# A change to a kernel

A Trainium2 kernel in Tile. Each change is traced through the code before it is run; then its result is given, and at the end why.

## The inputs

From the reference program:

~~~python
D_MODEL = 1024
BATCH = 1
SEQ = 1024
DEPTH = 1
GRID_W = 64
CTX_LEN = 256
EPS = 1e-6
CONV_W = 4
N_BRANCH = 3
S5_WIDTH = D_MODEL // 2
S5_GROUP = 16
S5_GROUPS = S5_WIDTH // S5_GROUP
S5_STATE = 64
M2_HEAD_DIM = 64
M2_INNER = D_MODEL
M2_HEADS = M2_INNER // M2_HEAD_DIM
M2_GROUPS = 4
M2_HPG = M2_HEADS // M2_GROUPS
M2_STATE = 64
M2_CHUNK = 128
M2_CONV_DIM = M2_INNER + 2 * M2_GROUPS * M2_STATE
LRU_WIDTH = D_MODEL // 2
LRU_BLOCKS = 8
LRU_BLOCK = LRU_WIDTH // LRU_BLOCKS
LRU_C = 8.0
N_EXPERTS = 16
CAPACITY = 2
D_EXPERT = D_MODEL
D_IN = S5_WIDTH + M2_INNER + M2_CONV_DIM + 2 * M2_HEADS + 2 * LRU_WIDTH + N_BRANCH * D_MODEL
kernel_name = 'hybrid_s5_ssd_rglru_ecmoe_diffusion'
~~~

The reference program's inputs, by name, type and shape:

~~~text
x: float32 [1, 1024, 1024]
c: float32 [1, 1024]
ctx: float32 [1, 256, 1024]
c_ctx: float32 [1024]
w_mod: float32 [1, 1024, 6144]
b_mod: float32 [1, 6144]
norm1_g: float32 [1, 1024]
norm2_g: float32 [1, 1024]
w_in: float32 [1, 1024, 7200]
s5_lam_re: float32 [1, 2, 32, 64]
s5_lam_im: float32 [1, 2, 32, 64]
s5_log_step: float32 [1, 2, 32]
s5_b_re: float32 [1, 2, 32, 64, 16]
s5_b_im: float32 [1, 2, 32, 64, 16]
s5_c_re: float32 [1, 2, 32, 16, 64]
s5_c_im: float32 [1, 2, 32, 16, 64]
s5_d: float32 [1, 512]
s5_w_glu: float32 [1, 512, 2048]
m2_conv_w: float32 [1, 4, 1536]
m2_conv_b: float32 [1, 1536]
m2_dt_bias: float32 [1, 2, 16]
m2_a_log: float32 [1, 2, 16]
m2_d: float32 [1, 16]
m2_norm_g: float32 [1, 1024]
m2_w_out: float32 [1, 1024, 1024]
lru_conv_w: float32 [1, 4, 512]
lru_conv_b: float32 [1, 512]
lru_w_a: float32 [1, 2, 8, 64, 64]
lru_b_a: float32 [1, 2, 512]
lru_w_x: float32 [1, 2, 8, 64, 64]
lru_b_x: float32 [1, 2, 512]
lru_lam: float32 [1, 2, 512]
lru_w_out: float32 [1, 512, 1024]
w_o: float32 [1, 1024, 1024]
moe_w_router: float32 [1, 1024, 16]
moe_w1: float32 [1, 16, 1024, 1024]
moe_w3: float32 [1, 16, 1024, 1024]
moe_w2: float32 [1, 16, 1024, 1024]
final_norm_g: float32 [1024]
~~~

## The kernel

This version passes the check below. Parts that the changes do not touch are left out, as marked.

~~~python
import math
from contextlib import ExitStack
import concourse.bass as bass
import concourse.tile as tile
from concourse import mybir
from concourse._compat import with_exitstack
F32 = mybir.dt.float32
F32R = mybir.dt.float32r
U32 = mybir.dt.uint32
I32 = mybir.dt.int32
AF = mybir.ActivationFunctionType
ALU = mybir.AluOpType
AX = mybir.AxisListType
PSUM = bass.MemoryType.PSUM
DRAM = bass.MemoryType.DRAM
P = 128
D = 1024
KC = 8
S = 1024
# ... lines 20 to 31 stand in the diff
@with_exitstack
def backbone(ctx: ExitStack, tc: tile.TileContext, I, out, dbg=None, stop=None):
    nc = tc.nc
    V, A, G, T, Y = nc.vector, nc.scalar, nc.gpsimd, nc.tensor, nc.sync
    def emit(name, t, dt=F32):
        if dbg is None:
            return
        shape = tuple(t.shape)
        o = nc.dram_tensor("dbg_" + name, shape, dt, kind="ExternalOutput").ap()
        Y.dma_start(o, t)
        dbg.append("dbg_" + name)
    cp = ctx.enter_context(tc.tile_pool(name="const", bufs=1))
    dr = ctx.enter_context(tc.tile_pool(name="dram", bufs=1, space=DRAM))
    wstack = ctx.enter_context(ExitStack())
    wp = wstack.enter_context(tc.tile_pool(name="wp", bufs=2))
    psstack = ctx.enter_context(ExitStack())
    psp = psstack.enter_context(tc.tile_pool(name="psp", bufs=1, space=PSUM, reuse_waits="tile"))
    bankh = [lambda nm: psp.tile([P, 512], F32, tag="b", name=nm, bufs=5)]
    def bank(name):
        return bankh[0](name)
# ... lines 52 to 55 left out
    G.iota(jp, pattern=[[1, P]], base=0, channel_multiplier=-1, allow_small_or_imprecise_dtypes=True)
    V.tensor_scalar(ident, jp, 0.0, None, op0=ALU.is_equal)
    mle = cp.tile([P, P], F32, name="mle")
    V.tensor_scalar(mle, jp, 0.0, None, op0=ALU.is_ge)
    mge = cp.tile([P, P], F32, name="mge")
    V.tensor_scalar(mge, jp, 0.0, None, op0=ALU.is_le)
# ... lines 62 to 70 left out
    hcp = cstack.enter_context(tc.tile_pool(name="hcp", bufs=1, reuse_waits="tile"))
    hch = hcp.tile([P, KC, SC], F32R, name="hch")
    hcl = hcp.tile([P, KC, SC], F32R, name="hcl")
    pcols = cp.tile([P, P], F32, name="pcols")
    ccols = cp.tile([P, 64], F32, name="ccols")
    with tc.tile_pool(name="pq", bufs=1, reuse_waits="tile") as pq:
        prow = pq.tile([P, P], F32, name="prow")
        PC = {}
        at = 0
        G.memset(prow, 0.0)
        for nm, src, n in (("b_mod", I["b_mod"], 48), ("n1g", I["norm1_g"], 8), ("m2g", I["m2_norm_g"], 8),
                           ("m2cb", I["m2_conv_b"], 12), ("lcb", I["lru_conv_b"], 4), ("s5d", I["s5_d"], 4),
                           ("lba", I["lru_b_a"], 8), ("lbx", I["lru_b_x"], 8), ("llam", I["lru_lam"], 8)):
# ... lines 84 to 94 left out
    def pc(nm, k):
        return pcols[:, PC[nm] + k:PC[nm] + k + 1]
    with tc.tile_pool(name="p0", bufs=1, reuse_waits="tile") as p0:
# ... lines 98 to 100 left out
        scc = cp.tile([P, KC, 2], F32, name="scc")
# ... lines 102 to 132 left out
        pm = bank("pm")
        for j in range(KC):
            wm = p0.tile([P, 2048], F32, tag="wm", name=f"wm{j}", bufs=2)
# ... lines 136 to 138 left out
        mrow = p0.tile([2, 2048], F32, tag="wm", name="mrow", bufs=2)
# ... lines 140 to 157 left out
    if dbg is not None:
        emit("hx", hxh.bitcast(F32)); emit("hxl", hxl.bitcast(F32)); emit("hc", hch.bitcast(F32))
    if stop == "h":
# ... lines 161 to 172 stand in the diff
            T.matmul(ps, wh(k), xh(k), start=(first and k == 0), stop=False)
            T.matmul(ps, wh(k), xl(k), start=False, stop=False)
            T.matmul(ps, wl(k), xh(k), start=False, stop=(last and k == nk - 1))
    def proj(col, m, joint, nm, evac):
        hi, lo = load_w(I["w_in"], 7200, col, m, KC, nm)
        chunks = [(0, 512, hxh, hxl, 0), (512, 512, hxh, hxl, 512)]
        if joint:
            chunks.append((1024, 256, hch, hcl, 0))
# ... lines 181 to 187 stand in the diff
    xbcd = [dr.tile([P, ST], F32, name=f"xbcd{t}") for t in range(12)]
    dt = cp.tile([P, 320], F32, name="dt")
    dtb = cp.tile([32, 1], F32, name="dtb")
    Y.dma_start(dtb, dap(I["m2_dt_bias"], 0, [[1, 32], [1, 1]]))
    with tc.tile_pool(name="p1", bufs=1, reuse_waits="tile") as p1:
# ... lines 193 to 195 left out
        for e, nm in enumerate(("s5_lam_re", "s5_lam_im")):
            ln = p1.tile([32, 2, 64], F32, tag="ln", name=f"ln{e}", bufs=2)
# ... lines 198 to 207 left out
        V.tensor_scalar(a8, arai, 8.0, None, op0=ALU.mult)
# ... lines 209 to 229 left out
        V.tensor_scalar(par[:, 0:1], par[:, 1:2], -1.0, 1.0, op0=ALU.mult, op1=ALU.add)
        def sincos(ang, tmp, co, si):
            V.tensor_scalar(tmp, ang, INV_2PI, MAGIC, op0=ALU.mult, op1=ALU.add)
# ... lines 233 to 248 stand in the diff
            nb = nA[:, None, :].to_broadcast(shp)
            V.tensor_mul(ang, arai[:, 1, :, None].to_broadcast(shp), nb)
            V.tensor_mul(mag, arai[:, 0, :, None].to_broadcast(shp), nb)
            A.activation(mag, mag, AF.Exp)
            sincos(ang, tmp, pw[:, 0], pw[:, 1])
            V.tensor_mul(pw[:, 0], pw[:, 0], mag)
            V.tensor_mul(pw[:, 1], pw[:, 1], mag)
            den = q5("den", 256).rearrange("p (a g) -> p a g", a=8)
            lr, li = lam[:, 0], lam[:, 1]
            br, bi = pw[:, 0, :, 17], pw[:, 1, :, 17]
            V.tensor_mul(den[:, 0], lr, lr)
            V.tensor_mul(den[:, 1], li, li)
            V.tensor_add(den[:, 0], den[:, 0], den[:, 1])
            V.reciprocal(den[:, 0], den[:, 0])
# ... lines 263 to 265 left out
            V.tensor_add(den[:, 2], den[:, 2], den[:, 3])
            V.tensor_mul(den[:, 6], den[:, 2], den[:, 0])
            V.tensor_mul(den[:, 2], bi, lr)
# ... lines 269 to 275 stand in the diff
                    Y.dma_start(Bn[e][64 * d:64 * d + 64], dap(I[nm], 32768 * d, [[16, 64], [1024, 32], [1, 16]]))
            cr = den[:, 6, :, None].to_broadcast([P, 32, 16])
            ci = den[:, 7, :, None].to_broadcast([P, 32, 16])
            tb2 = q5("tb2", 512).rearrange("p (g i) -> p g i", i=16)
            V.tensor_mul(cB[:, 0], Bn[0], cr)
            V.tensor_mul(tb2, Bn[1], ci)
            V.tensor_sub(cB[:, 0], cB[:, 0], tb2)
# ... lines 283 to 293 stand in the diff
        Cv = Cn.rearrange("p e (g o) -> p e g o", o=16)
        ud = [dr.tile([P, 8, 160], F32, name=f"ud{c}") for c in range(4)]
        yd = [dr.tile([P, 8, P], F32, name=f"yd{c}") for c in range(4)]
        ush = {}
        def u_proj(ctile):
            u = p1.tile([P, 8, 160], F32, tag="ush", name=f"ush{ctile}", bufs=2)
            ush[ctile] = u
            def ev(ps, t0, n):
                if t0 < S:
                    h = t0 // 512
                    A.copy(u[:, :, 32 + h:160:2], ps.rearrange("p (t w) -> p t w", w=64))
                else:
                    A.copy(u[:, :, 0:32], ps[:, :n].rearrange("p (c t) -> p t c", t=8))
# ... lines 307 to 322 stand in the diff
            V.tensor_mul(mc, a8[:, 0, gsl, None].to_broadcast([P, 4, 32]), nJ[:, None, 0:32].to_broadcast([P, 4, 32]))
# ... lines 324 to 330 stand in the diff
            G.memset(rho[0:64, :, 0:1], 0.0)
            G.memset(rho[64:128, :, 127:128], 0.0)
            sh4 = [P, 4, 8, 16]
            pr = pw[:, 0, gsl, 9:17, None].to_broadcast(sh4)
            pi = pw[:, 1, gsl, 9:17, None].to_broadcast(sh4)
            br = cB[:, 0, gsl, None, :].to_broadcast(sh4)
            bi = cB[:, 1, gsl, None, :].to_broadcast(sh4)
# ... lines 338 to 350 stand in the diff
                    T.transpose(tb[:, g * P:(g + 1) * P], PT[e][:, g * P:(g + 1) * P], ident)
                A.copy(Pm[:, e], tb.rearrange("p (g c) -> p g c", g=4))
            shg = [P, 4, 9, 16]
            gr = pw[:, 0, gsl, 0:9, None].to_broadcast(shg)
# ... lines 355 to 375 stand in the diff
                        T.matmul(kb[r, e * 144:e * 144 + 144], lh(slice(64, 128), q), Gt[64:128, q, g, :], start=(q == 0), stop=(q == 1))
            rsb = p1.tile([64, 240], F32, tag="rsb", name=f"rsb{hb}", bufs=2)
            for e in range(2):
                for o, src in ((slice(0, 112), kb[0:64, e * 144 + 32:e * 144 + 144]), (slice(112, 240), kf[0:64, e * 128:e * 128 + 128]),
                               (slice(112, 128), kb[0:64, e * 144:e * 144 + 16])):
                    if e == 0 and o.stop != 128:
                        V.tensor_scalar(rsb[:, o], src, par[:, 0:1], None, op0=ALU.mult)
# ... lines 383 to 391 stand in the diff
                Y.dma_start(U[16 * s:16 * s + 16, 0:640].rearrange("i (g c) -> i g c", g=4),
                            dap(ud[ctile], (half * 64 * 8 + s) * 160, [[1280, 16], [16 * 1280, 4], [1, 160]]))
# ... lines 394 to 418 left out
            tw = t5("wt")
# ... lines 420 to 432 left out
            E2 = [t5("ea"), t5("eb")]
            V.tensor_mul(v3(E2[0]), v3(W[0]), cx_)
            V.tensor_mul(v3(tw), v3(W[1]), sx_)
# ... lines 436 to 442 stand in the diff
                T.matmul(yp[:, g, :], Gt[:, 0, g, 16:144], v3(E2[0])[:, g, :], start=False, stop=False)
                T.matmul(yp[:, g, :], Gt[:, 1, g, 16:144], v3(E2[1])[:, g, :], start=False, stop=True)
            ys = p1.tile([P, 4, P], F32, tag="ys", name=f"ys{hb}", bufs=1)
            A.copy(ys, yp)
            for s in range(8):
                Y.dma_start(dap(yd[ctile], (half * 64 * 8 + s) * P, [[8 * P, 16], [16 * 8 * P, 4], [1, P]]), ys[16 * s:16 * s + 16])
            if half == 1:
                yl = p1.tile([P, 8, P], F32, tag="ac", name=f"yl{ctile}", bufs=2)
                Y.dma_start(yl, yd[ctile])
                V.scalar_tensor_tensor(yl, ush[ctile][:, :, 32:160], pc("s5d", ctile), yl, op0=ALU.mult, op1=ALU.add)
                yn = p1.tile([P, S], F32, tag="ac", name=f"yn{ctile}", bufs=2)
# ... lines 454 to 460 stand in the diff
            def ev(ps, t0, n):
                o = 2 + t0 if t0 < S else 1029
                A.copy(xp[:, o:o + n], ps[:, :n])
            proj(col, P, True, nm, ev)
            ac = p1.tile([P, 1283], F32, tag="ac", name="ac_" + nm, bufs=2)
            A.activation(ac, xp[:, 0:1283], AF.Identity, bias=bias, scale=wcol(0))
            for k in range(1, 4):
                V.scalar_tensor_tensor(ac, xp[:, k:k + 1283], wcol(k), ac, op0=ALU.mult, op1=ALU.add)
            if func is not None:
# ... lines 470 to 488 stand in the diff
        proj(OFF_DT, 32, True, "dt", dt_ev)
        pd = bank("pd")
# ... lines 491 to 496 left out
    def softplus(x, n, pool, nm):
        t = [pool.tile([P, n], F32, tag=f"sp{q}", name=f"sp{q}_{nm}", bufs=1) for q in range(3)]
        A.activation(t[0], x, AF.Abs)
        A.activation(t[0], t[0], AF.Exp, scale=-1.0)
        V.tensor_scalar(t[1], t[0], 2.0, None, op0=ALU.add)
        V.reciprocal(t[1], t[1])
        V.tensor_mul(t[0], t[0], t[1])
        V.tensor_mul(t[1], t[0], t[0])
        V.tensor_scalar(t[2], t[1], 1.0 / 15.0, None, op0=ALU.mult)
        for q in (13, 11, 9, 7, 5, 3):
            V.scalar_tensor_tensor(t[2], t[2], 1.0 / q, t[1], op0=ALU.add, op1=ALU.mult)
        V.scalar_tensor_tensor(t[2], t[2], 1.0, t[0], op0=ALU.add, op1=ALU.mult)
# ... lines 509 to 563 stand in the diff
        arow = p2.tile([P, 32], F32, name="arow")
        Y.dma_start(arow, dap(I["m2_a_log"], 0, [[0, P], [1, 32]]))
        A.activation(arow, arow, AF.Exp)
        la = p2.tile(n3, F32, name="la")
# ... lines 568 to 583 left out
        V.tensor_scalar(dtd, dtd, 0.0, None, op0=ALU.min)
# ... lines 585 to 589 left out
        V.tensor_scalar(dout, dout, 0.0, None, op0=ALU.min)
# ... lines 591 to 596 left out
        for e, src in enumerate((XA, dout)):
# ... lines 598 to 606 left out
        for hh in range(2):
# ... lines 608 to 611 left out
        def ssd_group(g):
            xq = []
# ... lines 614 to 620 left out
            Cd = p2.tile([P, S], F32, tag="Cd", name=f"Cd{g}", bufs=1)
# ... lines 622 to 624 left out
            for c in (8, 9, 0, 7, 1, 6, 2, 5, 3, 4):
                tb = bank(f"xtt{g}{c}")
                for t in range(2):
# ... lines 628 to 633 stand in the diff
            for k in range(9):
                st = bank(f"st{g}{k}")
# ... lines 636 to 649 left out
            for c in range(8):
                q0 = c * P
                rowb = p2.tile([P, 2, 4, P], F32, tag="rowb", name=f"rowb{g}{c}", bufs=2)
                dec = p2.tile([P, 4, P], F32, tag="dec", name=f"dec{g}{c}", bufs=2)
# ... lines 654 to 662 left out
                for d in range(2):
                    for h in range(4):
                        V.tensor_scalar(rowb[:, d, h], rowb[:, d, h], XA[:, c, d, 4 * g + h:4 * g + h + 1], 0.0, op0=ALU.subtract, op1=ALU.min)
                A.activation(rowb, rowb, AF.Exp)
# ... lines 667 to 673 stand in the diff
                    for hh in range(2):
                        h = 2 * t + hh
# ... lines 676 to 680 left out
                if c % 4 == 3:
                    for t in range(2):
# ... lines 683 to 693 stand in the diff
                else:
# ... lines 695 to 703 stand in the diff
            T.matmul(pr_, ones, ssum[:, h * 512:(h + 1) * 512], start=True, stop=True)
            sl = rbc[:, h * 512:(h + 1) * 512]
            V.tensor_scalar(sl, pr_, 1.0 / D, EPS, op0=ALU.mult, op1=ALU.add)
        A.activation(rbc, rbc, AF.Sqrt)
# ... lines 708 to 745 stand in the diff
                for q, (wh, wl) in enumerate(ws):
                    ps = bank(f"bo{nm}{d}{h}{q}")
                    mm3(ps, lambda k: wh[:, k, :], lambda k: wl[:, k, :], lambda k: hi[k][:, sl], lambda k: lo[k][:, sl], n)
# ... lines 749 to 790 stand in the diff
    h2d = dr.tile([S, D], F32, name="h2d")
    rp = ctx.enter_context(tc.tile_pool(name="rp", bufs=1, reuse_waits="tile"))
# ... lines 793 to 801 left out
        return v[:, 2:3]
    with tc.tile_pool(name="p4", bufs=1, reuse_waits="tile") as p4:
# ... lines 804 to 817 stand in the diff
            t = p4.tile([P, D], F32, name="bc_" + nm)
            Y.dma_start(t, dap(modd, r * D, [[0, P], [1, D]]))
# ... lines 820 to 825 left out
        for i in range(8):
# ... lines 827 to 829 left out
            for n in range(2):
                ps = pbank(f"wo{i}{n}")
                sl = slice(n * 512, (n + 1) * 512)
                mm3(ps, lambda k: ms[k][0][:, i * P:(i + 1) * P], lambda k: ms[k][1][:, i * P:(i + 1) * P],
                    lambda k: wo[k][0][:, sl], lambda k: wo[k][1][:, sl], KC)
                V.tensor_mul(xr[:, sl], ps, bc["m2"][:, sl])
            V.tensor_add(xr, xr, xi)
            Y.dma_start(accd[i * P:(i + 1) * P, :], xr)
            v = p4.tile([P, 5], F32, tag="v4", name=f"v4{i}", bufs=2)
# ... lines 839 to 860 left out
            lt = bank(f"lt{i}")
# ... lines 862 to 870 left out
    for r in range(16):
        sl = slice(8 * r, 8 * r + 8)
# ... lines 873 to 879 left out
    T.transpose(pi_[:, 16:32], wts, ident[:16, :16])
    V.tensor_copy(idx, pi_[:, 0:16])
# ... lines 882 to 894 stand in the diff
            A.copy(a, raw)
            (G if j % 4 == 3 else V).tensor_sub(b, raw, a.bitcast(F32))
# ... lines 897 to 909 left out
        def mm_e(pss, X, src, e, nm):
            for j in range(KC):
                a, b = wload(src, e, j, nm)
                for n in range(2):
                    sl = slice(n * 512, (n + 1) * 512)
# ... lines 915 to 932 left out
        def stage_b(e, hid):
            X = tsplit(hid, f"h{e}")
            py = [psp5.tile([P, 512], F32, tag="py", name=f"py_{e}{n}", bufs=2) for n in range(2)]
            mm_e(py, X, I["moe_w2"], e, "w2")
            ys = p5.tile([P, D], F32, tag="ysm", name=f"ysm{e}", bufs=2)
            for n in range(2):
                sl = slice(n * 512, (n + 1) * 512)
# ... lines 940 to 943 left out
        psp5 = tc.alloc_tile_pool(name="psp5", bufs=1, space=PSUM, reuse_waits="tile")
        bankh[0] = lambda nm: psp5.tile([P, 512], F32, tag="tb", name=nm, bufs=2)
        prev = None
        for e in range(16):
            hid = stage_a(e)
            if prev is not None:
                stage_b(*prev)
            prev = (e, hid)
# ... lines 952 to 958 stand in the diff
            A.activation(o, t, AF.Square, accum_out=v[:, 4:5])
            rs = rstd_of(v[:, 4:5], v)
# ... lines 961 to 963 left out
def build(inputs, dbg=None, stop=None):
# ... lines 965 to 967 left out
    arrays, I = {}, {}
    for name in _INS:
        a = np.ascontiguousarray(inputs[name])
        arrays[f"in_{name}_dram"] = a
        I[name] = nc.dram_tensor(f"in_{name}_dram", a.shape, mybir.dt.from_np(a.dtype), kind="ExternalInput").ap()
    out = nc.dram_tensor("out_0_dram", (1, S, D), F32, kind="ExternalOutput").ap()
    with tile.TileContext(nc) as tc:
        backbone(tc, I, out, dbg=dbg, stop=stop)
# ... lines 976 to 981 left out
~~~

## The check

Each version is built for the chip and then run in the instruction-level simulator with its race detector on. The run must end, and the outputs must be finite and agree with the reference within bounds. A version can fail by a data race, a semaphore race, a deadlock, NaN or inf, wrong values, a read of memory that it has not written, or a refusal by the build. The simulator fills memory that was never written with NaN and refuses most reads of bytes that still belong to an earlier tile. Tile gives a tile its slot at its first write; tiles of one tag take their slots in the order in which the code first writes them, while other ready work may be reordered; a deadlock over slots is found when the kernel is built.

## Change 1, to the kernel above

~~~diff
--- before.py
+++ after.py
@@ -20,12 +20,15 @@
 SC = 256
 ST = S + SC
 EPS = 1e-6
+WPRI = 1500
+T5B = 7
+ERAW = 26
+S5B = {"Pm": 1, "Gt": 2, "co": 1, "si": 1, "rho": 1, "M": 2}
 TWO_PI = 2.0 * math.pi
 INV_2PI = 1.0 / TWO_PI
 MAGIC = 1.5 * 2.0 ** 23
 RC1 = 6.28125
-RC2 = 0.0019350051879882812
-RC3 = TWO_PI - RC1 - RC2
+RC2 = TWO_PI - RC1
 OFF_U, OFF_Z, OFF_XBC, OFF_DT, OFF_XL, OFF_GL, OFF_G = 0, 512, 1536, 3072, 3104, 3616, 4128
 def dap(t, off, dims):
     return bass.AP(tensor=t.tensor, offset=t.offset + off, ap=[list(d) for d in dims])
@@ -161,12 +164,13 @@
         cstack.close(); hstack.close()
         return
     def load_w(src, ld, col, m, nk, nm):
-        raw = wp.tile([P, nk, m], F32, tag="raw", name="raw_" + nm, bufs=3)
-        Y.dma_start(raw, dap(src, col, [[ld, P], [P * ld, nk], [1, m]]))
-        hi = wp.tile([P, nk, m], F32R, tag="whi", name="whi_" + nm, bufs=2)
-        lo = wp.tile([P, nk, m], F32R, tag="wlo", name="wlo_" + nm, bufs=2)
-        A.copy(hi, raw)
-        V.tensor_sub(lo, raw, hi.bitcast(F32))
+        with tc.high_priority(offset=WPRI):
+            raw = wp.tile([P, nk, m], F32, tag="raw", name="raw_" + nm, bufs=3)
+            Y.dma_start(raw, dap(src, col, [[ld, P], [P * ld, nk], [1, m]]))
+            hi = wp.tile([P, nk, m], F32R, tag="whi", name="whi_" + nm, bufs=2)
+            lo = wp.tile([P, nk, m], F32R, tag="wlo", name="wlo_" + nm, bufs=2)
+            A.copy(hi, raw)
+            V.tensor_sub(lo, raw, hi.bitcast(F32))
         return hi, lo
     def mm3(ps, wh, wl, xh, xl, nk, first=True, last=True):
         for k in range(nk):
@@ -181,7 +185,8 @@
         for (t0, n, xh, xl, s0) in chunks:
             ps = pbank(f"pj_{nm}_{t0}")
             mm3(ps[:m, :n], lambda k: hi[:, k, :], lambda k: lo[:, k, :], lambda k: xh[:, k, s0:s0 + n], lambda k: xl[:, k, s0:s0 + n], KC)
-            evac(ps, t0, n)
+            with tc.high_priority(offset=WPRI):
+                evac(ps, t0, n)
     s5_dram = dr.tile([4, P, S], F32, name="s5_dram")
     xcd = [dr.tile([P, ST], F32, name=f"xcd{t}") for t in range(4)]
     gld = [dr.tile([P, S], F32, name=f"gld{t}") for t in range(4)]
@@ -233,16 +238,15 @@
             V.tensor_scalar(tmp, tmp, MAGIC, None, op0=ALU.subtract)
             V.scalar_tensor_tensor(ang, tmp, -RC1, ang, op0=ALU.mult, op1=ALU.add)
             V.scalar_tensor_tensor(ang, tmp, -RC2, ang, op0=ALU.mult, op1=ALU.add)
-            V.scalar_tensor_tensor(ang, tmp, -RC3, ang, op0=ALU.mult, op1=ALU.add)
             V.tensor_scalar(ang, ang, -math.pi, math.pi, op0=ALU.max, op1=ALU.min)
             A.activation(si, ang, AF.Sin)
             A.activation(tmp, ang, AF.Sin, scale=0.5)
             A.activation(tmp, tmp, AF.Square)
             V.tensor_scalar(co, tmp, -2.0, 1.0, op0=ALU.mult, op1=ALU.add)
         pw = p1.tile([P, 2, 32, NT], F32, name="pw")
-        with tc.tile_pool(name="p1a", bufs=1, reuse_waits="tile") as p1a:
+        if True:
             shp = [P, 32, NT]
-            q5 = lambda nm, n: p1.tile([P, 640], F32, tag="t5", name=nm, bufs=7)[:, 0:n]
+            q5 = lambda nm, n: p1.tile([P, 640], F32, tag="t5", name=nm, bufs=T5B)[:, 0:n]
             ang = q5("ang", 32 * NT).rearrange("p (g b) -> p g b", b=NT)
             mag = q5("mag", 32 * NT).rearrange("p (g b) -> p g b", b=NT)
             tmp = q5("tmp", 32 * NT).rearrange("p (g b) -> p g b", b=NT)
@@ -269,7 +273,7 @@
             V.tensor_mul(den[:, 3], den[:, 1], li)
             V.tensor_sub(den[:, 2], den[:, 2], den[:, 3])
             V.tensor_mul(den[:, 7], den[:, 2], den[:, 0])
-            cB = p1.tile([P, 2, 32, 16], F32, name="cB")
+            cB = p1.tile([P, 3, 32, 16], F32, name="cB")
             Bn = [q5(f"Bn{e}", 512).rearrange("p (g i) -> p g i", i=16) for e in range(2)]
             for e, nm in enumerate(("s5_b_re", "s5_b_im")):
                 for d in range(2):
@@ -283,11 +287,12 @@
             V.tensor_mul(cB[:, 1], Bn[1], cr)
             V.tensor_mul(tb2, Bn[0], ci)
             V.tensor_add(cB[:, 1], cB[:, 1], tb2)
+            V.tensor_scalar(cB[:, 2], cB[:, 1], -1.0, None, op0=ALU.mult)
             Cn = p1.tile([P, 2, 512], F32, name="Cn")
             for e, nm in enumerate(("s5_c_re", "s5_c_im")):
                 cb_ = bank(f"cb{e}")
                 for b in range(4):
-                    ct_ = p1a.tile([P, 2, 64], F32, tag="cld", name=f"cld{e}{b}", bufs=2)
+                    ct_ = p1.tile([P, 2, 64], F32, tag="ln", name=f"cld{e}{b}", bufs=2)
                     Y.dma_start(ct_, dap(I[nm], b * P * 64, [[64, P], [32768, 2], [1, 64]]))
                     T.transpose(cb_[:, b * P:(b + 1) * P], ct_.rearrange("r d p -> r (d p)"), ident)
                 V.tensor_copy(Cn[:, e], cb_)
@@ -307,16 +312,17 @@
             proj(OFF_U + ctile * P, P, True, f"u{ctile}", ev)
             Y.dma_start(ud[ctile], u)
         rd = [dr.tile([64, 240], F32, name=f"rd{h}") for h in range(8)]
-        def s5_block(hb):
+        st5 = {}
+        def s5_tab(hb):
             ctile, half = divmod(hb, 2)
             g0 = 4 * hb
             gsl = slice(g0, g0 + 4)
-            t5 = lambda nm, n=640: p1.tile([P, n], F32, tag="t5", name=f"{nm}{hb}", bufs=7)
+            t5 = lambda nm, n=640: p1.tile([P, n], F32, tag="t5", name=f"{nm}{hb}", bufs=T5B)
             sh3 = [P, 4, 160]
             ang = t5("ra").rearrange("p (g c) -> p g c", g=4)
             tmp = t5("rt").rearrange("p (g c) -> p g c", g=4)
-            co = p1.tile(sh3, F32, tag="co", name=f"co{hb}", bufs=1)
-            si = p1.tile(sh3, F32, tag="si", name=f"si{hb}", bufs=1)
+            co = p1.tile(sh3, F32, tag="co", name=f"co{hb}", bufs=S5B["co"])
+            si = p1.tile(sh3, F32, tag="si", name=f"si{hb}", bufs=S5B["si"])
             V.tensor_mul(ang, a8[:, 1, gsl, None].to_broadcast(sh3), nJ[:, None, :].to_broadcast(sh3))
             sincos(ang, tmp, co, si)
             mc = p1.tile([P, 4, 32], F32, tag="mc", name=f"mc{hb}", bufs=1)
@@ -324,7 +330,7 @@
             A.activation(mc, mc, AF.Exp)
             V.tensor_mul(co[:, :, 0:32], co[:, :, 0:32], mc)
             V.tensor_mul(si[:, :, 0:32], si[:, :, 0:32], mc)
-            rho = p1.tile([P, 4, P], F32, tag="rho", name=f"rho{hb}", bufs=1)
+            rho = p1.tile([P, 4, P], F32, tag="rho", name=f"rho{hb}", bufs=S5B["rho"])
             r8 = p1.tile([P, 4], F32, tag="r8", name=f"r8{hb}", bufs=2)
             A.activation(r8, a8[:, 0, gsl], AF.Exp)
             A.copy(rho, r8[:, :, None].to_broadcast([P, 4, P]))
@@ -338,13 +344,13 @@
             v4 = lambda t: t[:, 0:512].rearrange("p (g s i) -> p g s i", g=4, s=8)
             PT = [t5("pta"), t5("ptb")]
             tm = t5("ptt")
-            V.tensor_mul(v4(PT[0]), pr, br)
-            V.tensor_mul(v4(tm), pi, bi)
-            V.tensor_sub(v4(PT[0]), v4(PT[0]), v4(tm))
-            V.tensor_mul(v4(PT[1]), pr, bi)
-            V.tensor_mul(v4(tm), pi, br)
-            V.tensor_add(v4(PT[1]), v4(PT[1]), v4(tm))
-            Pm = p1.tile([P, 2, 4, P], F32, tag="Pm", name=f"Pm{hb}", bufs=1)
+            G.tensor_mul(v4(PT[0]), pr, br)
+            G.tensor_mul(v4(tm), pi, bi)
+            G.tensor_sub(v4(PT[0]), v4(PT[0]), v4(tm))
+            G.tensor_mul(v4(PT[1]), pr, bi)
+            G.tensor_mul(v4(tm), pi, br)
+            G.tensor_add(v4(PT[1]), v4(PT[1]), v4(tm))
+            Pm = p1.tile([P, 2, 4, P], F32, tag="Pm", name=f"Pm{hb}", bufs=S5B["Pm"])
             for e in range(2):
                 tb = bank(f"ptb{hb}_{e}")
                 for g in range(4):
@@ -355,21 +361,21 @@
             gi = pw[:, 1, gsl, 0:9, None].to_broadcast(shg)
             c_r = Cv[:, 0, gsl, None, :].to_broadcast(shg)
             c_i = Cv[:, 1, gsl, None, :].to_broadcast(shg)
-            Gt = p1.tile([P, 2, 4, 144], F32, tag="Gt", name=f"Gt{hb}", bufs=1)
+            Gt = p1.tile([P, 2, 4, 144], F32, tag="Gt", name=f"Gt{hb}", bufs=S5B["Gt"])
             vg = lambda t: t.rearrange("p g (b o) -> p g b o", b=9)
             tg = t5("gtt")[:, 0:576].rearrange("p (g c) -> p g c", g=4)
-            V.tensor_mul(vg(Gt[:, 0]), c_r, gr)
-            V.tensor_mul(vg(tg), c_i, gi)
-            V.tensor_sub(Gt[:, 0], Gt[:, 0], tg)
-            V.tensor_mul(vg(Gt[:, 1]), c_r, gi)
-            V.tensor_mul(vg(tg), c_i, gr)
-            V.scalar_tensor_tensor(Gt[:, 1], Gt[:, 1], -1.0, tg, op0=ALU.mult, op1=ALU.subtract)
+            G.tensor_mul(vg(Gt[:, 0]), c_r, gr)
+            G.tensor_mul(vg(tg), c_i, gi)
+            G.tensor_sub(Gt[:, 0], Gt[:, 0], tg)
+            G.tensor_mul(vg(Gt[:, 1]), c_r, gi)
+            G.tensor_mul(vg(tg), c_i, gr)
+            G.tensor_add(Gt[:, 1], Gt[:, 1], tg)
             kf = bank(f"kf{hb}")
             kb = bank(f"kb{hb}")
             for jj in range(2):
                 for e in range(2):
                     g = 2 * jj + e
-                    lh = lambda h, q: cB[h, q, g0 + 2 * jj:g0 + 2 * jj + 2, :].rearrange("p g i -> p (g i)")
+                    lh = lambda h, q: cB[h, 2 * q, g0 + 2 * jj:g0 + 2 * jj + 2, :].rearrange("p g i -> p (g i)")
                     r = slice(32 * jj, 32 * jj + 32)
                     for q in range(2):
                         T.matmul(kf[r, e * 128:e * 128 + 128], lh(slice(0, 64), q), Gt[0:64, q, g, 0:128], start=(q == 0), stop=(q == 1))
@@ -383,9 +389,14 @@
                     else:
                         V.scalar_tensor_tensor(rsb[:, o], src, par[:, e:e + 1], rsb[:, o], op0=ALU.mult, op1=ALU.add)
             Y.dma_start(rd[hb], rsb)
-            M = p1.tile([P, 4, P], F32, tag="M", name=f"M{hb}", bufs=1)
+            M = p1.tile([P, 4, P], F32, tag="M", name=f"M{hb}", bufs=S5B["M"])
             for s in range(8):
                 Y.dma_start(M[16 * s:16 * s + 16], dap(rd[hb], (7 - s) * 16, [[240, 16], [16 * 240, 4], [1, P]]))
+            st5[hb] = (co, si, rho, Pm, Gt, M)
+        def s5_dat(hb):
+            ctile, half = divmod(hb, 2)
+            t5 = lambda nm, n=640: p1.tile([P, n], F32, tag="t5", name=f"{nm}{hb}", bufs=T5B)
+            co, si, rho, Pm, Gt, M = st5.pop(hb)
             U = p1.tile([P, 641], F32, tag="U", name=f"U{hb}", bufs=2)
             G.memset(U[:, 640:641], 0.0)
             for s in range(8):
@@ -436,7 +447,7 @@
             V.tensor_sub(E2[0][:, 0:512], E2[0][:, 0:512], tw[:, 0:512])
             V.tensor_mul(v3(E2[1]), v3(W[0]), sx_)
             V.tensor_mul(v3(tw), v3(W[1]), cx_)
-            V.tensor_add(E2[1][:, 0:512], E2[1][:, 0:512], tw[:, 0:512])
+            V.scalar_tensor_tensor(E2[1][:, 0:512], E2[1][:, 0:512], -1.0, tw[:, 0:512], op0=ALU.mult, op1=ALU.subtract)
             yp = bank(f"yp{hb}").rearrange("p (g c) -> p g c", g=4)
             for g in range(4):
                 T.matmul(yp[:, g, :], M[:, g, :], U[:, g * 160 + 32:g * 160 + 160], start=True, stop=False)
@@ -454,7 +465,7 @@
                 A.activation(yn.rearrange("p (h t w) -> p t w h", h=2, t=8), yl.rearrange("p t (w h) -> p t w h", h=2), AF.Gelu_apprx_tanh)
                 Y.dma_start(s5_dram[ctile], yn)
         def conv_proj(col, wcol, bias, nm, func, dst):
-            xp = p1.tile([P, 1286], F32, tag="xp", name="xp_" + nm, bufs=2)
+            xp = p1.tile([P, 1286], F32, tag="xp", name="xp_" + nm, bufs=1)
             G.memset(xp[:, 0:2], 0.0)
             G.memset(xp[:, 1026:1029], 0.0)
             G.memset(xp[:, 1285:1286], 0.0)
@@ -470,19 +481,31 @@
                 A.activation(ac, ac, func)
             Y.dma_start(dst[:, 0:S], ac[:, 0:S])
             Y.dma_start(dst[:, S:ST], ac[:, 1027:1283])
+        def xl_task(t):
+            conv_proj(OFF_XL + t * P, lambda k: ccols[:, 48 + 4 * k + t:49 + 4 * k + t], pc("lcb", t), f"xl{t}", None, xcd[t])
+        def gl_task(t):
+            def ev(ps, t0, n):
+                gt = p1.tile([P, 512], F32, tag="ys", name=f"gt{t}_{t0}", bufs=1)
+                A.activation(gt, ps, AF.Gelu_apprx_tanh)
+                Y.dma_start(gld[t][:, t0:t0 + n], gt)
+            proj(OFF_GL + t * P, P, False, f"gl{t}", ev)
+        def xb_task(t):
+            conv_proj(OFF_XBC + t * P, lambda k: ccols[:, 12 * k + t:12 * k + t + 1], pc("m2cb", t), f"xb{t}", AF.Silu, xbcd[t])
+        tasks = [lambda t=t: xb_task(t) for t in (8, 10, 0, 1, 2, 3, 9, 11, 4, 5, 6, 7)]
+        tasks += [lambda t=t: xl_task(t) for t in range(4)] + [lambda t=t: gl_task(t) for t in range(4)]
+        s5_tab(0)
         for ctile in range(4):
             u_proj(ctile)
         for hb in range(8):
-            s5_block(hb)
-        for t in range(4):
-            conv_proj(OFF_XL + t * P, lambda k, t=t: ccols[:, 48 + 4 * k + t:49 + 4 * k + t], pc("lcb", t), f"xl{t}", None, xcd[t])
-            def ev(ps, t0, n, t=t):
-                gt = p1.tile([P, 512], F32, tag="gt", name=f"gt{t}_{t0}", bufs=1)
-                A.activation(gt, ps, AF.Gelu_apprx_tanh)
-                Y.dma_start(gld[t][:, t0:t0 + n], gt)
-            proj(OFF_GL + t * P, P, False, f"gl{t}", ev)
-        for t in (8, 10, 0, 1, 2, 3, 9, 11, 4, 5, 6, 7):
-            conv_proj(OFF_XBC + t * P, lambda k, t=t: ccols[:, 12 * k + t:12 * k + t + 1], pc("m2cb", t), f"xb{t}", AF.Silu, xbcd[t])
+            if hb < 7:
+                s5_tab(hb + 1)
+            s5_dat(hb)
+            n = 3 if hb < 4 else 2
+            for _ in range(n):
+                if tasks:
+                    tasks.pop(0)()
+        for t in tasks:
+            t()
         dtT = p1.tile([32, ST], F32, tag="ac", name="dtT", bufs=2)
         def dt_ev(ps, t0, n):
             A.activation(dtT[:, t0:t0 + n], ps[:32, :n], AF.Identity, bias=dtb)
@@ -509,55 +532,11 @@
         V.tensor_scalar(t[1], x, 0.0, None, op0=ALU.max)
         V.scalar_tensor_tensor(x, t[2], 2.0, t[1], op0=ALU.mult, op1=ALU.add)
     lru_dram = dr.tile([4, P, S], F32, name="lru_dram")
+    modd = dr.tile([4, D], F32, name="modd")
     m2_dram = dr.tile([8, P, S], F32, name="m2_dram")
     rowsd = dr.tile([2, 32, S], F32, name="rowsd")
     rbd = dr.tile([1, S], F32, name="rbd")
     with tc.tile_pool(name="p2", bufs=1, reuse_waits="tile") as p2:
-        lsp = p2.tile([P, 8], F32, name="lsp")
-        V.tensor_scalar(lsp, pcols[:, PC["llam"]:PC["llam"] + 8], -1.0, None, op0=ALU.mult)
-        softplus(lsp, 8, p2, "l")
-        lsc = p2.tile([P, 2, 8], F32, name="lsc")
-        V.tensor_scalar(lsc[:, 0], lsp, -8.0, None, op0=ALU.mult)
-        V.tensor_scalar(lsc[:, 1], lsp, 8.0, None, op0=ALU.mult)
-        SQE = math.sqrt(EPS)
-        def lru_tile(t):
-            lt = lambda nm, b=1: p2.tile([P, ST], F32, tag=nm, name=f"{nm}{t}", bufs=b)
-            xc = lt("lxc")
-            Y.dma_start(xc, xcd[t])
-            lw = p2.tile([P, 2, 2, P], F32, tag="lw", name=f"lw{t}", bufs=1)
-            G.memset(lw, 0.0)
-            for e, nm in enumerate(("lru_w_a", "lru_w_x")):
-                for hh in range(2):
-                    Y.dma_start(lw[64 * hh:64 * hh + 64, e, :, 64 * hh:64 * hh + 64],
-                                dap(I[nm], (2 * t + hh) * 4096, [[64, 64], [8 * 4096, 2], [1, 64]]))
-            hs = None
-            for d in range(2):
-                r, ig = lt("lr"), lt("li")
-                for e, (dst, bn) in enumerate(((r, "lba"), (ig, "lbx"))):
-                    for (t0, n) in ((0, 512), (512, 512), (1024, 256)):
-                        ps = bank(f"lps{t}{d}{e}{t0}")
-                        T.matmul(ps[:, :n], lw[:, e, d, :], xc[:, t0:t0 + n], start=True, stop=True)
-                        A.activation(dst[:, t0:t0 + n], ps[:, :n], AF.Sigmoid, bias=pc(bn, 4 * d + t))
-                a, q = lt("la"), lt("lq")
-                A.activation(a, r, AF.Exp, scale=lsc[:, 0, 4 * d + t:4 * d + t + 1])
-                A.activation(r, r, AF.Tanh, scale=lsc[:, 1, 4 * d + t:4 * d + t + 1])
-                V.tensor_mul(q, a, a)
-                V.scalar_tensor_tensor(q, q, 1.0, r, op0=ALU.add, op1=ALU.mult)
-                A.activation(q, q, AF.Sqrt)
-                V.tensor_mul(ig, ig, xc)
-                V.scalar_tensor_tensor(ig, q, SQE, ig, op0=ALU.max, op1=ALU.mult)
-                if d == 0:
-                    V.tensor_tensor_scan(q[:, S:ST], a[:, S:ST], ig[:, S:ST], 0.0, op0=ALU.mult, op1=ALU.add)
-                    hs = p2.tile([P, S], F32, tag="lh", name=f"lh{t}", bufs=1)
-                    V.tensor_tensor_scan(hs, a[:, 0:S], ig[:, 0:S], q[:, ST - 1:ST], op0=ALU.mult, op1=ALU.add)
-                else:
-                    V.tensor_tensor_scan(q[:, S:ST][:, ::-1], a[:, S:ST][:, ::-1], ig[:, S:ST][:, ::-1], 0.0, op0=ALU.mult, op1=ALU.add)
-                    V.tensor_tensor_scan(q[:, 0:S][:, ::-1], a[:, 0:S][:, ::-1], ig[:, 0:S][:, ::-1], q[:, S:S + 1], op0=ALU.mult, op1=ALU.add)
-                    V.tensor_add(hs, hs, q[:, 0:S])
-                    gl = a[:, 0:S]
-                    Y.dma_start(gl, gld[t])
-                    V.tensor_mul(hs, hs, gl)
-                    Y.dma_start(lru_dram[t], hs)
         n3 = [P, 10, 2, 16]
         softplus(dt, 320, p2, "d")
         dtv = dt.rearrange("p (c d h) -> p c d h", c=10, d=2)
@@ -628,6 +607,9 @@
                     T.transpose(tb[:, t * P:(t + 1) * P], xq[t][:, c * P:(c + 1) * P], ident)
                 T.transpose(tb[:, 256:320], Bc[:, c * P:(c + 1) * P], ident[:64, :64])
                 A.copy(xt[:, c], tb[:, 0:320])
+            zs = [p2.tile([P, S], F32, tag="zs", name=f"zs{g}{t}", bufs=2) for t in range(2)]
+            for t in range(2):
+                proj(OFF_Z + (2 * g + t) * P, P, False, f"z{g}{t}", lambda ps, t0, n, t=t: A.activation(zs[t][:, t0:t0 + n], ps, AF.Silu))
             Ent = p2.tile([P, 8, 256], F32, tag="Ent", name=f"Ent{g}", bufs=1)
             Sp = None
             v4 = lambda t: t.rearrange("p (h e) -> p h e", h=4)
@@ -667,7 +649,7 @@
                 for d in range(2):
                     for h in range(4):
                         V.scalar_tensor_tensor(rowb[:, d, h], rowb[:, d, h], dtv[:, c, d, 4 * g + h:4 * g + h + 1], CB[:, d], op0=ALU.mult, op1=ALU.mult)
-                V.tensor_mul(dec, dec, Cd[:, None, q0:q0 + P].to_broadcast([P, 4, P]))
+                G.tensor_mul(dec, dec, Cd[:, None, q0:q0 + P].to_broadcast([P, 4, P]))
                 if c % 4 == 0:
                     yps = [bank(f"yps{g}{c}{t}") for t in range(2)]
                 for t in range(2):
@@ -683,11 +665,7 @@
                         sl = xq[t][:, (c // 4) * 512:(c // 4 + 1) * 512]
                         V.scalar_tensor_tensor(sl, sl, Dc[:, 2 * g + t:2 * g + t + 1], yps[t], op0=ALU.mult, op1=ALU.add)
             for t in range(2):
-                def ev(ps, t0, n, t=t):
-                    zs = p2.tile([P, 512], F32, tag="zs", name=f"zs{g}{t}{t0}", bufs=1)
-                    A.activation(zs, ps, AF.Silu)
-                    V.tensor_mul(xq[t][:, t0:t0 + n], xq[t][:, t0:t0 + n], zs)
-                proj(OFF_Z + (2 * g + t) * P, P, False, f"z{g}{t}", ev)
+                V.tensor_mul(xq[t][:, 0:S], xq[t][:, 0:S], zs[t])
                 Y.dma_start(m2_dram[2 * g + t], xq[t][:, 0:S])
                 if g == 0 and t == 0:
                     A.activation(ssum, xq[t][:, 0:S], AF.Square)
@@ -695,9 +673,23 @@
                     sq = p2.tile([P, S], F32, tag="sq", name=f"sq{g}{t}", bufs=1)
                     A.activation(sq, xq[t][:, 0:S], AF.Square)
                     G.tensor_add(ssum, ssum, sq)
+        for half in range(2):
+            pm = bank(f"pm2_{half}")
+            for j in range(KC):
+                for q in range(2):
+                    wm = p2.tile([P, 1024], F32, tag="wm2", name=f"wm{half}{j}{q}", bufs=2)
+                    Y.dma_start(wm, dap(I["w_mod"], j * 6 * D + 2 * D + half * 2 * D + q * D, [[KC * 6 * D, P], [1, 1024]]))
+                    for n in range(2):
+                        r = 32 * (2 * q + n)
+                        T.matmul(pm[r:r + 1, :], scc[:, j, 0:1], wm[:, n * 512:(n + 1) * 512], start=(j == 0), stop=(j == KC - 1))
+            for n in range(4):
+                mr = p2.tile([P, 512], F32, tag="mr", name=f"mr{half}{n}", bufs=1)
+                r = slice(32 * n, 32 * n + 1)
+                Y.dma_start(mr[r], dap(I["b_mod"], 2 * D + half * 2 * D + n * 512, [[1, 1], [1, 512]]))
+                V.tensor_add(mr[r], mr[r], pm[r, :])
+                Y.dma_start(dap(modd, half * 2 * D + n * 512, [[1, 1], [1, 512]]), mr[r])
         for g in range(4):
             ssd_group(g)
-            lru_tile(g)
         rbc = p2.tile([P, S], F32, tag="sq", name="rbc", bufs=1)
         for h in range(2):
             pr_ = bank(f"rb{h}")
@@ -708,38 +700,38 @@
         V.reciprocal(rbc, rbc)
         Y.dma_start(rbd, rbc[0:1, :])
     if dbg is not None:
-        emit("lru", lru_dram); emit("m2", m2_dram); emit("rbc", rbd)
+        emit("m2", m2_dram); emit("rbc", rbd)
     if stop == "p2":
         hstack.close()
         return
-    p3s = ExitStack()
-    p3 = p3s.enter_context(tc.tile_pool(name="p3", bufs=1, reuse_waits="tile"))
-    merged = [p3.tile([P, S], F32, name=f"mg{k}") for k in range(KC)]
-    rbc = p3.tile([P, S], F32, name="rbc3")
-    Y.dma_start(rbc, dap(rbd, 0, [[0, P], [1, S]]))
-    def load_y(src, n, scale=None):
+    mgd = [dr.tile([KC, P, S], F32, name=f"mgd{i}") for i in range(2)]
+    mstack = ExitStack()
+    def load_y(pool, src, n, scale=None):
         hi, lo = [], []
         for k in range(n):
-            raw = p3.tile([P, S], F32, tag="yraw", name="yraw", bufs=1)
+            raw = pool.tile([P, S], F32, tag="yraw", name="yraw", bufs=2)
             Y.dma_start(raw, src[k])
             if scale is not None:
                 V.tensor_scalar(raw, raw, scale(k), None, op0=ALU.mult)
-            a = p3.tile([P, S], F32R, tag="yhl", name="yhi", bufs=16)
-            b = p3.tile([P, S], F32R, tag="yhl", name="ylo", bufs=16)
+            a = pool.tile([P, S], F32R, name=f"yhi{k}")
+            b = pool.tile([P, S], F32R, name=f"ylo{k}")
             A.copy(a, raw)
             V.tensor_sub(b, raw, a.bitcast(F32))
             hi.append(a)
             lo.append(b)
         return hi, lo
-    def sigm(ps, nm):
-        t = p3.tile([P, 512], F32, tag="sg", name=nm, bufs=3)
+    def sigm(pool, ps, nm):
+        t = pool.tile([P, 512], F32, tag="sg", name=nm, bufs=3)
         A.activation(t, ps, AF.Sigmoid)
         return t
-    def branch(src, n, w, wcols, gate, nm, scale=None):
-        hi, lo = load_y(src, n, scale)
+    def branch(pool, src, n, w, wcols, gate, nm, prev, done, scale=None, rbc=None):
+        hi, lo = load_y(pool, src, n, scale)
         for d in range(KC):
             ws = [load_w(w, wcols, c0 + d * P, P, n, f"{nm}{d}_{c0}") for c0 in range(0, wcols, D)]
             gw = load_w(I["w_in"], 7200, OFF_G + gate * D + d * P, P, KC, f"{nm}g{d}")
+            mg = pool.tile([P, S], F32, tag="mg", name=f"mg{nm}{d}", bufs=2)
+            if prev is not None:
+                Y.dma_start(mg, prev[d])
             for h in range(2):
                 sl = slice(h * 512, (h + 1) * 512)
                 po = []
@@ -749,42 +741,85 @@
                     po.append(ps)
                 pg = pbank(f"bg{nm}{d}{h}")
                 mm3(pg, lambda k: gw[0][:, k, :], lambda k: gw[1][:, k, :], lambda k: hxh[:, k, sl], lambda k: hxl[:, k, sl], KC)
-                sg = sigm(pg, "sgg")
-                if len(po) == 2:
-                    s2 = sigm(po[1], "sgl")
-                    V.tensor_mul(s2, s2, po[0])
-                    V.tensor_mul(merged[d][:, sl], s2, sg)
+                with tc.high_priority(offset=WPRI):
+                    sg = sigm(pool, pg, "sgg")
+                    if len(po) == 2:
+                        s2 = sigm(pool, po[1], "sgl")
+                        V.tensor_mul(s2, s2, po[0])
+                        V.tensor_mul(mg[:, sl], s2, sg)
+                    else:
+                        if rbc is not None:
+                            G.tensor_mul(sg, sg, rbc[:, sl])
+                        V.tensor_mul(sg, sg, po[0])
+                        V.tensor_add(mg[:, sl], mg[:, sl], sg)
+            done(d, mg)
+    with tc.tile_pool(name="p3a", bufs=1, reuse_waits="tile") as p3a:
+        lsp = p3a.tile([P, 8], F32, name="lsp")
+        V.tensor_scalar(lsp, pcols[:, PC["llam"]:PC["llam"] + 8], -1.0, None, op0=ALU.mult)
+        softplus(lsp, 8, p3a, "l")
+        lsc = p3a.tile([P, 2, 8], F32, name="lsc")
+        V.tensor_scalar(lsc[:, 0], lsp, -8.0, None, op0=ALU.mult)
+        V.tensor_scalar(lsc[:, 1], lsp, 8.0, None, op0=ALU.mult)
+        SQE = math.sqrt(EPS)
+        def lru_tile(t):
+            lt = lambda nm, b=1: p3a.tile([P, ST], F32, tag=nm, name=f"{nm}{t}", bufs=b)
+            xc = lt("lxc")
+            Y.dma_start(xc, xcd[t])
+            lw = p3a.tile([P, 2, 2, P], F32, tag="lw", name=f"lw{t}", bufs=1)
+            G.memset(lw, 0.0)
+            for e, nm in enumerate(("lru_w_a", "lru_w_x")):
+                for hh in range(2):
+                    Y.dma_start(lw[64 * hh:64 * hh + 64, e, :, 64 * hh:64 * hh + 64],
+                                dap(I[nm], (2 * t + hh) * 4096, [[64, 64], [8 * 4096, 2], [1, 64]]))
+            hs = None
+            for d in range(2):
+                r, ig = lt("lr"), lt("li")
+                for e, (dst, bn) in enumerate(((r, "lba"), (ig, "lbx"))):
+                    for (t0, n) in ((0, 512), (512, 512), (1024, 256)):
+                        ps = bank(f"lps{t}{d}{e}{t0}")
+                        T.matmul(ps[:, :n], lw[:, e, d, :], xc[:, t0:t0 + n], start=True, stop=True)
+                        A.activation(dst[:, t0:t0 + n], ps[:, :n], AF.Sigmoid, bias=pc(bn, 4 * d + t))
+                a, q = lt("la"), lt("lq")
+                A.activation(a, r, AF.Exp, scale=lsc[:, 0, 4 * d + t:4 * d + t + 1])
+                A.activation(r, r, AF.Tanh, scale=lsc[:, 1, 4 * d + t:4 * d + t + 1])
+                V.tensor_mul(q, a, a)
+                V.scalar_tensor_tensor(q, q, 1.0, r, op0=ALU.add, op1=ALU.mult)
+                A.activation(q, q, AF.Sqrt)
+                V.tensor_mul(ig, ig, xc)
+                V.scalar_tensor_tensor(ig, q, SQE, ig, op0=ALU.max, op1=ALU.mult)
+                if d == 0:
+                    V.tensor_tensor_scan(q[:, S:ST], a[:, S:ST], ig[:, S:ST], 0.0, op0=ALU.mult, op1=ALU.add)
+                    hs = p3a.tile([P, S], F32, tag="lh", name=f"lh{t}", bufs=1)
+                    V.tensor_tensor_scan(hs, a[:, 0:S], ig[:, 0:S], q[:, ST - 1:ST], op0=ALU.mult, op1=ALU.add)
                 else:
-                    if nm == "m":
-                        G.tensor_mul(sg, sg, rbc[:, sl])
-                    V.tensor_mul(sg, sg, po[0])
-                    V.tensor_add(merged[d][:, sl], merged[d][:, sl], sg)
-    branch(s5_dram, 4, I["s5_w_glu"], 2 * D, 0, "s")
-    branch(lru_dram, 4, I["lru_w_out"], D, 2, "l")
-    branch(m2_dram, 8, I["m2_w_out"], D, 1, "m", scale=lambda k: pc("m2g", k))
+                    V.tensor_tensor_scan(q[:, S:ST][:, ::-1], a[:, S:ST][:, ::-1], ig[:, S:ST][:, ::-1], 0.0, op0=ALU.mult, op1=ALU.add)
+                    V.tensor_tensor_scan(q[:, 0:S][:, ::-1], a[:, 0:S][:, ::-1], ig[:, 0:S][:, ::-1], q[:, S:S + 1], op0=ALU.mult, op1=ALU.add)
+                    V.tensor_add(hs, hs, q[:, 0:S])
+                    gl = a[:, 0:S]
+                    Y.dma_start(gl, gld[t])
+                    V.tensor_mul(hs, hs, gl)
+                    Y.dma_start(lru_dram[t], hs)
+        for t in range(4):
+            lru_tile(t)
+        branch(p3a, s5_dram, 4, I["s5_w_glu"], 2 * D, 0, "s", None, lambda d, mg: Y.dma_start(mgd[0][d], mg))
     if dbg is not None:
-        for k in range(KC):
-            emit(f"merged{k}", merged[k])
-    modd = dr.tile([4, D], F32, name="modd")
-    for half in range(2):
-        pm = bank(f"pm2_{half}")
-        for j in range(KC):
-            for q in range(2):
-                wm = p3.tile([P, 1024], F32, tag="yraw", name=f"wm{half}{j}{q}", bufs=1)
-                Y.dma_start(wm, dap(I["w_mod"], j * 6 * D + 2 * D + half * 2 * D + q * D, [[KC * 6 * D, P], [1, 1024]]))
-                for n in range(2):
-                    r = 32 * (2 * q + n)
-                    T.matmul(pm[r:r + 1, :], scc[:, j, 0:1], wm[:, n * 512:(n + 1) * 512], start=(j == 0), stop=(j == KC - 1))
-        for n in range(4):
-            mr = p3.tile([P, 512], F32, tag="sg", name=f"mr{half}{n}", bufs=3)
-            r = slice(32 * n, 32 * n + 1)
-            Y.dma_start(mr[r], dap(I["b_mod"], 2 * D + half * 2 * D + n * 512, [[1, 1], [1, 512]]))
-            V.tensor_add(mr[r], mr[r], pm[r, :])
-            Y.dma_start(dap(modd, half * 2 * D + n * 512, [[1, 1], [1, 512]]), mr[r])
-    mgd = dr.tile([KC, P, S], F32, name="mgd")
-    for k in range(KC):
-        Y.dma_start(mgd[k], merged[k])
-    p3s.close()
+        emit("lru", lru_dram)
+    with tc.tile_pool(name="p3b", bufs=1, reuse_waits="tile") as p3b:
+        rbc = p3b.tile([P, S], F32, name="rbc3")
+        Y.dma_start(rbc, dap(rbd, 0, [[0, P], [1, S]]))
+        branch(p3b, m2_dram, 8, I["m2_w_out"], D, 1, "m", mgd[0], lambda d, mg: Y.dma_start(mgd[1][d], mg), scale=lambda k: pc("m2g", k), rbc=rbc)
+    mp = tc.alloc_tile_pool(name="mp", bufs=1, reuse_waits="tile", side="right")
+    ms = []
+    def mdone(d, mg):
+        a = mp.tile([P, S], F32R, name=f"mhi{d}")
+        b = mp.tile([P, S], F32R, name=f"mlo{d}")
+        A.copy(a, mg)
+        V.tensor_sub(b, mg, a.bitcast(F32))
+        ms.append((a, b))
+        if dbg is not None:
+            emit(f"merged{d}", mg)
+    with tc.tile_pool(name="p3c", bufs=1, reuse_waits="tile") as p3c:
+        branch(p3c, lru_dram, 4, I["lru_w_out"], D, 2, "l", mgd[1], mdone)
     hstack.close()
     wstack.close()
     accd = dr.tile([S, D], F32, name="accd")
@@ -804,14 +839,13 @@
         def split4(src, nm):
             raw = p4.tile([P, D], F32, tag="raw4", name="r_" + nm, bufs=3)
             Y.dma_start(raw, src)
-            a = p4.tile([P, D], F32R, tag="hl4", name="h_" + nm, bufs=32)
-            b = p4.tile([P, D], F32R, tag="hl4", name="l_" + nm, bufs=32)
+            a = p4.tile([P, D], F32R, tag="hl4", name="h_" + nm, bufs=16)
+            b = p4.tile([P, D], F32R, tag="hl4", name="l_" + nm, bufs=16)
             A.copy(a, raw)
             V.tensor_sub(b, raw, a.bitcast(F32))
             return a, b
-        ms, wo = [], []
+        wo = []
         for k in range(KC):
-            ms.append(split4(mgd[k], f"mg{k}"))
             wo.append(split4(dap(I["w_o"], k * P * D, [[D, P], [1, D]]), f"wo{k}"))
         bc = {}
         for nm, r in (("m2", 0), ("m3", 1), ("m4", 2)):
@@ -882,13 +916,14 @@
     V.tensor_copy(wtT, pi_[:, 16:32])
     if dbg is not None:
         emit("idx", idu, U32)
+    mp.release()
     with tc.tile_pool(name="p5", bufs=1, reuse_waits="tile") as p5:
         m5 = p5.tile([P, D], F32, name="m5")
         Y.dma_start(m5, dap(modd, 3 * D, [[0, P], [1, D]]))
         fg = p5.tile([P, D], F32, name="fg")
         Y.dma_start(fg, dap(I["final_norm_g"], 0, [[0, P], [1, D]]))
         def wload(src, e, j, nm):
-            raw = p5.tile([P, D], F32, tag="eraw", name=f"er_{nm}{e}_{j}", bufs=8)
+            raw = p5.tile([P, D], F32, tag="eraw", name=f"er_{nm}{e}_{j}", bufs=ERAW)
             Y.dma_start(raw, dap(src, e * D * D + j * D, [[KC * D, P], [1, D]]))
             a = p5.tile([P, D], F32R, tag="ehi", name=f"eh_{nm}{e}_{j}", bufs=4)
             b = p5.tile([P, D], F32R, tag="elo", name=f"el_{nm}{e}_{j}", bufs=4)
@@ -952,7 +987,7 @@
         stage_b(*prev)
         psp5.release()
         for i in range(8):
-            t = p5.tile([P, D], F32, tag="eraw", name=f"fx{i}", bufs=8)
+            t = p5.tile([P, D], F32, tag="eraw", name=f"fx{i}", bufs=ERAW)
             Y.dma_start(t, accd[i * P:(i + 1) * P, :])
             o = p5.tile([P, D], F32, tag="xs", name=f"fo{i}", bufs=2)
             v = p5.tile([P, 5], F32, tag="v5", name=f"v5{i}", bufs=4)
~~~

### Trace

Step 1. The diff in order.
- Constants: `WPRI`, `T5B`, `ERAW`, `S5B`; RC3 is folded into RC2.
- `load_w` and `evac`: wrapped in `tc.high_priority`. Tags raw (3), whi (2), wlo (2) are unchanged.
- `sincos`: one reduction step fewer.
- p1a is gone. `cld` moves to p1 tag "ln" (2). `cB` grows to three planes.
- `s5_block` is split into `s5_tab` and `s5_dat`, with `st5` between them. Gt and M get 2 slots; PT and Gt arithmetic moves to GpSimd; the sign of `Gt[:, 1]` flips.
- `E2[1]` is negated. `lh` reads plane `2 * q`.
- xp goes to 1 slot. gt takes tag "ys". xb, xl and gl work becomes `tasks`, run between the `s5_dat` calls.
- p2: LRU moves out, zs is computed before the chunks, the `dec` product goes to GpSimd, and the modulation matmuls use tags "wm2" and "mr".
- p3 becomes p3a, p3b, p3c with DRAM `mgd[0]`, `mgd[1]`. Pool mp sits on the right side; p4 hl4 has 16 slots; p5 eraw has 26.

Step 2. Range reduction: is the merged constant accurate enough? RC1 = 6.28125 is 201/32, so `tmp * RC1` is exact for moderate integer tmp. RC2 is about 0.0019353. Its fp32 relative rounding near 6e-8, times 0.0019 and a tmp of 1000, gives about 1e-7. The clamp to plus or minus pi stays in place, so this is harmless.

Step 3. Signs. Before, `Gt[:, 1]` was -(c_r·gi + c_i·gr). Now `G.tensor_add(Gt[:, 1], Gt[:, 1], tg)` leaves the positive sum. The kf and kb products use `lh(..., q)` = `cB[h, 2 * q, ...]`: plane 0 for q=0, plane 2 = -cB[1] for q=1, so the product is the same. The yp product uses `Gt[:, 1]` with `E2[1]`, now -(a) - tw, which is also unchanged. PT reads planes 0 and 1, both written as before.

Step 4. GpSimd operands. PT, tm, pw, cB, Cn, Gt and tg are SBUF tiles with at most three free dimensions. `dec` and `Cd` are p2 tiles. GpSimd cannot touch PSUM, and none of these operands is in PSUM. Legal.

Step 5. "ln": `ln{e}` is [32,2,64] and `cld` is [P,2,64], both with bufs=2. Each cld is read by one transpose and freed. No other tag closes a loop with it.

Step 6. Rotation of "ush". `u = p1.tile([P, 8, 160], F32, tag="ush", ..., bufs=2)`. The calls `for ctile in range(4): u_proj(ctile)` come before the hb loop. ush0 and ush1 take both slots. ush2 needs ush0 released. The last reader of ush0 is `V.scalar_tensor_tensor(yl, ush[ctile][:, :, 32:160], ...)` under `if half == 1`, which is in `s5_dat(1)`. So the first evacuation of u_proj(2) waits for `s5_dat(1)` to reach that line.

Step 7. What does u_proj(2) hold while it waits? Its proj has `joint` True, giving chunks 0, 512 and 1024, which is three PSUM tiles from `pbank`. The definition of `pbank` is in left-out lines. PSUM has 8 banks and tag "b" takes 5, so a separate pbank tag has at most 3 slots; if pbank shared tag "b" there would be 5. u_proj(2) and u_proj(3) together need 6 such tiles. None can be evacuated before ush0 is freed, since `ev` is their reader and writes the waiting ush tile. In either arrangement no pbank tile later than those of u_proj(3) can be obtained before `s5_dat(1)` gets to its stt.

Step 8. Did the old order tolerate this? There, s5_block(0) and s5_block(1) followed with no proj between. They use `bank` and the tags t5, U, ys and "ac". The first "ac" tile was yl0. It could be written at once, ush0 was freed, and u_proj(2) went on. With 3 separate pbank slots that closes safely.

Step 9. The new order of "ac" (bufs=2). For hb=0 the code runs `s5_tab(1)`, `s5_dat(0)`, then with n=3 pops xb_task(8), xb_task(10) and xb_task(0). Each conv_proj writes `ac = p1.tile([P, 1283], F32, tag="ac", name="ac_" + nm, bufs=2)`. Only then, at hb=1, does `s5_dat(1)` write `yl = p1.tile(..., tag="ac", name=f"yl{ctile}", bufs=2)`. First writes within one tag follow code order, so "ac" goes ac_xb8, ac_xb10, ac_xb0, yl0, yn0.

Step 10. Is ac_xb8 obtainable? `A.activation(ac, xp[:, 0:1283], ...)` reads xp, which is filled by the evacuations of `proj(col, P, True, nm, ev)`. Those need three pbank tiles, which come after the six of u_proj(2) and u_proj(3). By step 7 they are unavailable. The chain is:
- ac_xb8 waits for the pbank tiles of xb8;
- those wait for u_proj(3) and u_proj(2) to be evacuated;
- the u_proj(2) evacuation waits for the slot of ush0;
- ush0 waits for the stt that reads yl0;
- yl0 waits for its turn in "ac", behind ac_xb8.
This is a closed cycle.

Step 11. Can `high_priority` break it? It moves the rank of ready work. The evacuation of u_proj(2) is not ready without a slot, and the order inside a tag is fixed. Could yl0 take the idle second "ac" slot? There are two free slots, but the order rule puts three ac tiles first. Could ush0 be freed sooner? `Y.dma_start(ud[ctile], u)` is an earlier reader; the stt remains. The cycle holds on every schedule.

Step 12. Remaining places. st5 overlap: co, si, rho and Pm have one slot, and `s5_tab(hb+1)` comes before `s5_dat(hb)`. `s5_tab(1)` writes co1 while co0 awaits its readers in `s5_dat(0)`. Tag t5 has 7 slots, and `s5_tab(1)` takes ra1 and rt1 for sincos. The waiting writes of si1 and co1 can hold them, while PT of tab 1 and its tm, gtt tiles precede the t5 tiles of dat 0 in order. Pm1 waits for Pm0, which is read in dat 0. That is tight or cyclic as well: ra1 waits on si1 and rt1 on co1, leaving five slots for the t5 tiles of dat 0, whose count is in left-out lines. It points to the same class of failure.

Step 13. p3: `mgd[0]` is written by the s branch before the m branch reads it, and `mgd[1]` before the l branch. `modd` is written in p2 and read in p4. `lru_dram` is filled in p3a before p3c. Every new read has its writer.

Step 14. Weighing. Signs, operands and DRAM hand-overs hold. The cycle ush – yl0 – "ac" – pbank – ush rests on printed lines and the 8-bank bound, and needs no particular timing. Slot deadlocks are found at build time, before any value is computed. The forecast is a deadlock.

Verdict before the run: it deadlocks (chance of passing: 7 in 100).

### Result

The version was refused by the build.

~~~text
ValueError: Not enough space for pool "p3c" with 54 kb per partition, max_allocated=0 in MemoryType.SB. There was 47.21875 kb per partition left
  Pool allocated at kernel.py:821
  line 1014, in kernel: nc, arrays = build(inputs)
  line 1010, in build: backbone(tc, I, out, dbg=dbg, stop=stop)
~~~

## Trying a fix

The message says that pool "p3c" asks for 54 KiB where 47.21875 are left. In branch, with n = 4, yraw takes 8, the eight yhi/ylo tiles 32, mg 8 and sg 6, which makes 54. The change placed mp, sixteen tiles or 64 KiB, beside hx and wp while p3c is open. A repair must save 6.78125 KiB. mg can rotate in yraw's two slots, because every raw tile is split before the first mg is used; that gives 46 and leaves both tags' shape and depth alone. Pools are placed before scheduling, so the cycle of steps 6 to 11 can still follow: u_proj(2) and u_proj(3) must come after s5_dat(1) and s5_dat(3). Step 12's wait on later code is likely a second one, since co, si, rho and Pm have one slot; s5_tab(hb + 1) therefore follows s5_dat(hb).

~~~diff
--- before.py
+++ after.py
@@ -495,10 +495,12 @@
         tasks += [lambda t=t: xl_task(t) for t in range(4)] + [lambda t=t: gl_task(t) for t in range(4)]
         s5_tab(0)
-        for ctile in range(4):
+        for ctile in range(2):
             u_proj(ctile)
         for hb in range(8):
+            s5_dat(hb)
             if hb < 7:
                 s5_tab(hb + 1)
-            s5_dat(hb)
+            if hb in (1, 3):
+                u_proj(2 + hb // 2)
             n = 3 if hb < 4 else 2
             for _ in range(n):
@@ -730,5 +732,5 @@
             ws = [load_w(w, wcols, c0 + d * P, P, n, f"{nm}{d}_{c0}") for c0 in range(0, wcols, D)]
             gw = load_w(I["w_in"], 7200, OFF_G + gate * D + d * P, P, KC, f"{nm}g{d}")
-            mg = pool.tile([P, S], F32, tag="mg", name=f"mg{nm}{d}", bufs=2)
+            mg = pool.tile([P, S], F32, tag="yraw", name=f"mg{nm}{d}", bufs=2)
             if prev is not None:
                 Y.dma_start(mg, prev[d])
~~~

p3c falls to 46 KiB, under the 47.21875 left. In the p1 loop the waits for slots of ush, ac, co, si, rho and Pm now point to earlier code, so the cycle opens. The main risk is p5, placed later: eraw with 26 slots alone is 104 KiB, and the tiles of rp and of the left-out lines are not printed. Left-out uses of p4 tags are a smaller risk. Passing is somewhat likelier than not. Chance of passing: 66 in 100.

The patched version passed the check.

The build accepts the pools and the check passes, so the space fault is cured, though not run on a chip. "leaves both tags' shape and depth alone" is false: four slots become two, shared by `yraw` and `mg`. "must come after" is too strong: four ush slots would also open that cycle. The s5_tab move, resting partly on left-out lines, may over-order: in tag "t5" the tiles of `s5_tab(hb + 1)` now come after those of `s5_dat(hb)`. Neither p1 move was tested alone.

## Why change 1 failed

The rule is a space total: pools that are open together share one partition. With `hxh`, `hxl` and `wp`, p3c and `mp` come to 210, above the roughly 208 KiB that the Trainium skill (SBUF — State Buffer) gives as usable on trn2, before the constants. The old p3 needed 110 (merged 32, rbc 4, yraw 4, yhl 64, sg 6). It fitted because no `mp` stood beside it, which left 111.21875.

On a chip. The build refuses this version, so no program exists and nothing reaches a chip.

The trace in hindsight. No step added up p3a, p3b or p3c. Step 1 noted "Pool mp sits on the right side", and step 13 asked only who writes `mgd`, `modd` and `lru_dram`. The space that p3c needs beside `mp` was never weighed.

Step 14 forecast a slot deadlock, which is not what the build reported. The refusal came while `backbone` was still being traced, so the space error is met before any scheduling.

The cycle of steps 9 to 11 is neither shown nor refuted (not run). The patched version lacks it: `u_proj(2)` and `u_proj(3)` now follow `s5_dat(1)` and `s5_dat(3)`, after the last reader of the ush slot each needs. Step 12 left its own fault undecided, and so do the runs: the patched version puts `s5_tab(hb + 1)` after `s5_dat(hb)`, so the order it feared no longer occurs.

To carry over. When a change opens a new pool or keeps one open longer, such as `mp` beside `p3c`, add up tag by tag what each pool needs while its neighbours are still open, and do this before looking for slot cycles.
